# A change to a kernel

A Trainium2 kernel in Tile for eight cores. Each change is traced through the code before it is run; then its result is given, and at the end why.

## The inputs

From the reference program:

~~~python
D_MODEL = 1024
BATCH = 1
SEQ = 2048
DEPTH = 1
N_HEADS = 16
HEAD_DIM = D_MODEL // N_HEADS
N_MIXERS = 2
CHUNK = 64
LEFT_CHUNKS = 8
BAND = (LEFT_CHUNKS + 1) * CHUNK
REL_CLIP = 128
N_REL = (CHUNK - 1) + REL_CLIP + 1
Q_BLOCK = 128
D_FF = int(math.ceil(D_MODEL * 8 / 3 / 256) * 256)
N_A_LAYERS = (DEPTH + N_MIXERS - 1) // N_MIXERS
RMS_EPS = 1e-6
kernel_name = "hybrid_chunkattn_stickbreak_trunk"
_drawn_inputs = setup_float32
def setup_float32(seed: int = 0) -> dict:
    key = jax.random.key(0)
    ks = jax.random.split(key, 12)
    d, f = D_MODEL, D_FF
    nrm = lambda k, shape, fan: jax.random.normal(k, shape, jnp.float32) * (fan ** -0.5)
    gain = lambda k: 1.0 + 0.02 * jax.random.normal(k, (DEPTH, d), jnp.float32)
    return {
        "x": jax.random.normal(ks[0], (BATCH, SEQ, d), jnp.float32),
        "g_pre_mix": gain(ks[1]),
        "g_post_mix": gain(ks[2]),
        "w_qkv": nrm(ks[3], (DEPTH, d, 3 * d), d),
        "w_o": nrm(ks[4], (DEPTH, d, d), d),
        "rel_bias": 0.5 * jax.random.normal(ks[5], (N_A_LAYERS, N_HEADS, N_REL), jnp.float32),
        "g_pre_ffn": gain(ks[6]),
        "g_post_ffn": gain(ks[7]),
        "w_gate": nrm(ks[8], (DEPTH, d, f), d),
        "w_up": nrm(ks[9], (DEPTH, d, f), d),
        "w_down": nrm(ks[10], (DEPTH, f, d), f),
    }
def setup_float32(seed=0):
    import zlib
    import numpy as np
    out = dict(_drawn_inputs(seed))
    spreads = {}
    factors = {'g_post_mix': 3.414, 'g_pre_ffn': 3.305, 'g_post_ffn': 4.957}
    for name, (base, spread) in spreads.items():
        noise = np.random.default_rng([zlib.crc32(name.encode()), seed]).standard_normal(out[name].shape)
        drawn = base * np.exp(spread * noise) if base else spread * noise
        out[name] = __import__('jax').numpy.asarray(drawn.astype(out[name].dtype))
    for name, factor in factors.items():
        out[name] = (out[name] * factor).astype(out[name].dtype)
    return out
def setup_inputs():
    return {k: jnp.asarray(v).astype(jnp.bfloat16) for k, v in setup_float32(0).items()}
~~~

## The kernel

This version passes the check below. Parts that the changes do not touch are left out, as marked.

~~~python
import numpy as np
import concourse.bass as bass
import concourse.tile as tile
from concourse import mybir
from concourse.libnrt import (
    PhysicalAddress,
    get_dma_mask_from_physical,
    logical_to_physical_core_id,
)
BF = mybir.dt.bfloat16
F32 = mybir.dt.float32
ACT = mybir.ActivationFunctionType
ALU = mybir.AluOpType
EPS = 1e-6
H = 16
FF = 2816
NF = 22
FORCE = 0
def input_shard_spec():
    return {"x": (None, ("core_a", "core_b", "hbm"), None)}
def _peer(arm, r):
    lg = arm.logical - arm.logical % 8 + r
    me = logical_to_physical_core_id(arm.logical, arm.node_id_4, trn_type="TRN2")
    phys = logical_to_physical_core_id(lg, arm.node_id_4, trn_type="TRN2")
    pa = PhysicalAddress.from_phys(phys)
    return dict(
        pid=pa.pnc,
        routing_id=pa.rid,
        dma_engine_mask=get_dma_mask_from_physical(me, phys),
    )
def _inc(arm, src):
    lg = arm.logical - arm.logical % 8 + src
    me = logical_to_physical_core_id(arm.logical, arm.node_id_4, trn_type="TRN2")
    phys = logical_to_physical_core_id(lg, arm.node_id_4, trn_type="TRN2")
    return bin(get_dma_mask_from_physical(phys, me)).count("1")
def kernel(tc, ins, outs):
# ... lines 37 to 39 left out
    GROUPS = [list(range(8))]
    POOL, SP = mybir.EngineType.Pool, mybir.EngineType.SP
    from contextlib import ExitStack
    es = ExitStack()
    with es:
        sb = es.enter_context(tc.sbuf_pool(name="sb", bufs=1))
        dr = es.enter_context(
            tc.tile_pool(name="dr", bufs=1, space=bass.MemoryType.DRAM)
        )
        ps = es.enter_context(tc.psum_pool(name="ps", bufs=1))
        def T(name, shape, dtype, offset):
            return sb.tile(shape, dtype, name=name, offset=offset)
        WK, WV, WQ, WO, GA, UP, REST = 0, 16384, 32768, 49152, 65536, 110592, 155648
        cur = [REST]
        def R(name, shape, dtype):
            n = int(np.prod(shape[1:])) * (2 if dtype == BF else 4)
            o = cur[0]
            cur[0] += (n + 31) // 32 * 32
            t = T(name, shape, dtype, o)
            return t
        wk = T("wk", [128, 8, 1024], BF, WK)
        wv = T("wv", [128, 8, 1024], BF, WV)
        wq = T("wq", [128, 8, 1024], BF, WQ)
        wo = T("wo", [128, 8, 1024], BF, WO)
        x_sb = R("x_sb", [128, 2, 1024], BF)
        act0_off = cur[0]
        cur[0] += 5632
        hT = T("hT", [128, 8, 256], BF, act0_off)
        x2 = [x_sb[:, i, :] for i in range(2)]
        gpm = R("gpm", [128, 1024], BF)
        qbd_off = cur[0]
        qbd = R("qbd", [128, 2, 8, 2, 128], BF)
        kt_own = R("kt_own", [128, 8, 256], BF)
# ... lines 73 to 76 left out
        eb = R("eb", [128, H, 2, 128], BF)
        ident = R("ident", [128, 128], BF)
        anti = R("anti", [128, 128], BF)
        gT = R("gT", [128, 16], F32)
# ... lines 81 to 86 left out
        def after(inst, *others):
            for o in others:
                tc.add_manual_dep(
                    inst.ins, o.ins.name,
                    mybir.DependencyInfo(mybir.DependencyClass.Sync, mybir.DependencyReason.DATA),
                    reason="bound the loads in flight",
                )
        def in_order(inst, other):
            tc.add_manual_dep(
                inst.ins, other.ins.name,
                mybir.DependencyInfo(mybir.DependencyClass.NoSync, mybir.DependencyReason.DATA),
                reason="issue the loads in this order",
            )
        stream = []
        def load(dst, src, ahead=4, behind=None):
            d = nc.sync.dma_start(out=dst, in_=src)
            if stream:
                in_order(d, stream[-1])
            if behind is None and len(stream) >= ahead:
                behind = stream[-ahead]
            if behind is not None:
                after(d, behind)
            stream.append(d)
            return d
        rb = T("rb", [H, 192], BF, GA)
        ext = T("ext", [H, 384], BF, GA + 512)
        nb = T("nb", [H, 1], F32, GA + 2048)
        graw = T("graw", [16, 128], BF, GA + 4096)
        x_v = x_d[0].rearrange("(t p) c -> p t c", p=128)
        wqkv_v = wqkv_d[0].rearrange("(k p) c -> p k c", p=128)
        nc.sync.dma_start(out=x_sb[:, 0, :], in_=x_v[:, 0, :])
        nc.scalar.dma_start(out=x_sb[:, 1, :], in_=x_v[:, 1, :])
        nc.sync.dma_start(
            out=graw[0:8, :], in_=ins["g_pre_mix"][0].rearrange("(a b) -> a b", b=128)
        )
        nc.scalar.dma_start(
            out=graw[8:16, :], in_=ins["g_pre_ffn"][0].rearrange("(a b) -> a b", b=128)
        )
        for k0 in range(0, 8, 2):
            load(wk[:, k0 : k0 + 2, :], wqkv_v[:, k0 : k0 + 2, 1024:2048], 99)
        nc.gpsimd.dma_start(out=rb[:], in_=ins["rel_bias"][0])
        warm = T("warm", [128, 128], BF, UP + 4096)
        nc.vector.memset(warm[:], 0.0)
        nc.vector.memset(mhalf, -0.5)
        nc.vector.memset(kt_halo[:], 0.0)
        nc.gpsimd.memset(ext[:], 1.0)
        wps = ps.tile([128, 128], F32, name="wps", tag="acc", bufs=2)
        for _ in range(23):
            nc.tensor.matmul(wps[:], lhsT=warm[:], rhs=warm[:], start=True, stop=True)
        nc.gpsimd.memset(anti[:], 0.0)
        nc.gpsimd.affine_select(
            out=anti[:], in_=anti[:], compare_op=ALU.not_equal, fill=1.0, base=-127,
            pattern=[[1, 128]], channel_multiplier=1,
        )
        nc.gpsimd.memset(ident[:], 0.0)
        nc.gpsimd.affine_select(
            out=ident[:], in_=ident[:], compare_op=ALU.not_equal, fill=1.0, base=0,
            pattern=[[-1, 128]], channel_multiplier=1,
        )
        nc.gpsimd.memset(v_halo[:, 1], 0.0)
        nstat = [0]
        rstd_last = []
        def st_col():
            c = nstat[0]
            nstat[0] += 1
            return stat[:, c : c + 1]
        def rstd_of(last, first=None):
            r, e = st_col(), st_col()
            if first is None:
                nc.gpsimd.tensor_scalar(e, last, EPS, None, ALU.add)
            else:
                f = st_col()
                nc.gpsimd.tensor_scalar(f, first, EPS, None, ALU.add)
                nc.gpsimd.tensor_tensor(e, last, f, ALU.add)
            rstd_last[:] = [nc.gpsimd.tensor_tensor(r, e, mhalf, ALU.pow)]
            return r
        sq = [T(f"sq{t}", [128, 1024], BF, UP + 2048 * t) for t in range(2)]
        dg = [T(f"dg{t}", [128, 128], F32, UP + 4608 + 512 * t) for t in range(2)]
        ones = T("ones", [128, 128], F32, UP + 5632)
        nc.vector.memset(ones[:], 1.0)
        ms = [st_col(), st_col()]
        nc.scalar.activation(sq[0][:], x_sb[:, 0, :], ACT.Square, scale=1.0 / 32, accum_out=ms[0])
        tps = {}
        for t in range(2):
            tt = ps.tile([128, 2, 4, 128], F32, name="tp", tag="st", bufs=2)
            for k0 in (0, 4):
                tps[t, k0] = tp = tt[:, k0 // 4]
                for k in range(4):
                    nc.tensor.matmul(
                        tp[:, k, :], lhsT=x_sb[:, t, (k0 + k) * 128 : (k0 + k + 1) * 128],
                        rhs=anti[:], start=True, stop=True,
                    )
            if t == 0:
                gps = ps.tile([128, 512], F32, name="gps", tag="o", bufs=2)
                nc.tensor.matmul(gps[:, 0:16], lhsT=graw[:], rhs=ident[0:16, 0:16], start=True, stop=True)
                nc.vector.tensor_copy(gT[:], gps[:, 0:16])
        for k in (0, 2):
            for t in range(2):
                dve_h = nc.vector.tensor_tensor(
                    hT[:, k : k + 2, t * 128 : (t + 1) * 128], tps[t, 0][:, k : k + 2],
                    gT[:, k : k + 2].unsqueeze(2).to_broadcast([128, 2, 128]), ALU.mult,
                )
        for t in range(2):
            for k in range(4):
                act_h = nc.scalar.activation(
                    hT[:, 4 + k, t * 128 : (t + 1) * 128], tps[t, 4][:, k], ACT.Copy,
                    scale=gT[:, 4 + k : 5 + k],
                )
        sq_1 = nc.vector.scalar_tensor_tensor(
            sq[1][:], x_sb[:, 1, :], 1.0 / 1024, x_sb[:, 1, :], ALU.mult, ALU.mult, accum_out=ms[1]
        )
        after(sq_1, dve_h)
# ... lines 199 to 203 left out
        ext_d = dr.tile([H, 384], BF, name="ext_d")
# ... lines 205 to 207 left out
        junk = T("junk", [H, 192], F32, GA + 9216)
        def count(v, lo, hi, c):
            o = junk if v.shape[0] == H else junkl
            nc.vector.scalar_tensor_tensor(o[:], v, lo, v, ALU.max, ALU.is_equal, accum_out=cnt[0 : v.shape[0], c : c + 1])
            nc.vector.scalar_tensor_tensor(o[:], v, hi, v, ALU.min, ALU.is_equal, accum_out=cnt[0 : v.shape[0], c + 1 : c + 2])
        one = st_col()
        nc.gpsimd.memset(one, 1.0)
        for k0 in range(0, 8, 2):
# ... lines 216 to 226 left out
        kacc = [ps.tile([128, 2, 256], F32, name="kacc", tag="acc", bufs=2)[:] for j in range(2)]
        kacc2 = ps.tile([128, 2, 2, 256], F32, name="kacc", tag="st", bufs=2)
        kacc += [kacc2[:, 0], kacc2[:, 1]]
        for k0 in range(0, 8, 2):
# ... lines 231 to 236 left out
        rps = ps.tile([128, 512], F32, name="rps", tag="o", bufs=2)
# ... lines 238 to 250 left out
        va = ps.tile([128, 2, 512], F32, name="va", tag="st", bufs=2)
        for n in range(2):
            vacc[0, n] = va[:, n]
            vacc[1, n] = ps.tile([128, 512], F32, name="va", tag="acc", bufs=2)[:]
        for k0 in range(0, 8, 2):
# ... lines 256 to 272 left out
        pieces = []
# ... lines 274 to 277 left out
        ) as cc:
            for arm in tc.SwitchCoreId([POOL], n=256):
                rank = arm.logical % 8
                if rank == 7:
                    cc.wait_entry_barrier(synchronizes=[kt_halo[:], v_halo[:]])
                for i, (own, _, slot) in enumerate(pieces):
                    for d in (1, 2):
# ... lines 285 to 288 left out
                for i, (_, _, slot) in enumerate(pieces):
                    inc = sum(_inc(arm, rank - d) for d in (1, 2) if rank - d >= 0)
                    if inc:
                        cc.wait_inc(
                            cc.sems[i], inc, acquire=[slot(0), slot(1)], expected_ns=(5000, 7000)[i]
                        )
        PB = [
# ... lines 296 to 298 left out
        OT = T("OT", [128, 8, 128], BF, WK + 12288)
# ... lines 300 to 304 left out
        def q_proj(m):
            qa = ps.tile([128, 512], F32, name="qa", tag="acc", bufs=2)
            for k in range(8):
                nc.tensor.matmul(
                    qa[:, 0:256], lhsT=wq[:, k, m * 128 : (m + 1) * 128], rhs=hT[:, k, :],
                    start=(k == 0), stop=(k == 7),
                )
            qv = qa[:, 0:256].rearrange("p (t q) -> p t q", q=128)[:, :, ::-1]
            rv = rbc[:].rearrange("p (t q) -> p t q", q=128)[:, :, ::-1]
            last = nc.vector.scalar_tensor_tensor(qbd[:, :, m, 0, :], qv, 0.125, rv, ALU.mult, ALU.mult)
            return last
        def kt_tile(i, m):
            if i < 4:
                return kt_halo[:, i // 2, m, (i % 2) * 128 : (i % 2 + 1) * 128]
            return kt_own[:, m, (i - 4) * 128 : (i - 3) * 128]
        def v_tile(i, h):
            if i < 4:
                return v_halo[:, i // 2, i % 2, h, :]
            return v_own[:, i - 4, h, :]
        npb = [0]
        pbuf = {}
        def scores(qt, m):
            pair = PB[npb[0] // 2 % 5]
            npb[0] += 1
            P = pbuf[qt, m] = pair[:, m % 2]
            half = [slice(0, 64), slice(64, 128)]
            s = ps.tile([128, 2, 4, 128], F32, name="s", tag="st", bufs=2)
# ... lines 332 to 342 left out
            s = ps.tile([128, 2, 4, 128], F32, name="s", tag="st", bufs=2)
# ... lines 344 to 353 left out
        def bias(qt, m, *behind):
            P = pbuf[qt, m]
            ebv = eb[:, 2 * m : 2 * m + 2, ::-1, :].rearrange("p h t q -> p t h q")
            after(nc.vector.tensor_tensor(P[:, 3:5], P[:, 3:5], ebv, ALU.mult), *behind)
        ops = {}
        on_done = {}
        def pv(qt, m):
            P = pbuf[qt, m]
            if m % 2 == 0:
                ops[qt] = ps.tile([128, 4, 65], F32, name="o", tag="acc" if qt and m >= 4 else "o", bufs=2)
# ... lines 364 to 378 left out
        def out_steps(qt, On, OT, mg, tag="acc", behind=None):
            for half in range(2):
                tp = ps.tile([128, 4, 128], BF, name="tpo", tag=tag, bufs=2)
# ... lines 382 to 387 left out
            for n in range(2):
                ma = ps.tile([128, 512], F32, name="ma", tag="acc", bufs=2)
# ... lines 390 to 417 left out
            nc.vector.tensor_scalar(h2[:], x2[qt], r2, None, ALU.mult)
        def out_proj(*args):
            for _ in out_steps(*args):
                pass
        def ffn_in(qt, tag="acc"):
            for half in range(2):
                tp2 = ps.tile([128, 4, 128], BF, name="tp2", tag=tag, bufs=2)
                for k in range(4):
                    nc.tensor.transpose(tp2[:, k, :], h2[:, (4 * half + k) * 128 : (4 * half + k + 1) * 128], ident[:])
                nc.vector.tensor_tensor(
                    h2T[qt][:, 4 * half : 4 * half + 4], tp2[:],
                    gT[:, 8 + 4 * half : 12 + 4 * half].unsqueeze(2).to_broadcast([128, 4, 128]), ALU.mult,
                )
        nth = [0]
        def ffn_up(rt, j):
            if j % 2:
                a = ps.tile([128, 2, 2, 128], F32, name="gu", tag="acc", bufs=2)
            else:
                a = ps.tile([128, 2, 2, 2, 128], F32, name="gu", tag="st", bufs=2)[:, 0]
            for gi, w in enumerate((wg, wu)):
                for c in range(2):
                    f = 2 * j + c
                    for k in range(8):
                        nc.tensor.matmul(
                            a[:, gi, c, :], lhsT=w[:, k, f * 128 : (f + 1) * 128], rhs=h2T[rt][:, k, :],
                            start=(k == 0), stop=(k == 7),
                        )
            t = th[nth[0] % 2]
            nth[0] += 1
            nc.scalar.activation(t[:], a[:, 0], ACT.Tanh, scale=0.5)
            nc.vector.scalar_tensor_tensor(t[:], t[:], 1.0, a[:, 0], ALU.add, ALU.mult)
            nc.vector.scalar_tensor_tensor(
                act[rt][:, 2 * j : 2 * j + 2, :], t[:], 0.5, a[:, 1], ALU.mult, ALU.mult
            )
        def with_true_max():
            for t in range(2):
                nc.sync.dma_start(out=x_sb[:, t, :], in_=x_v[:, t, :])
            a0 = act[0][:].rearrange("p a b -> p (a b)")
            a1 = act[1][:].rearrange("p a b -> p (a b)")
            fon = [a0[:, 0:1024], a0[:, 1024:2048]]
            P = a0[:, 2048:2688]
            PT = a1[:, 2048:2688].rearrange("p (t q) -> p t q", q=128)
            tab = a1[:, 0:2048].rearrange("p (h t k) -> p h t k", h=8, t=2)
            frb, fext = a0[0:H, 2048:2240], a0[0:H, 2240:2624]
            rbd = ins["rel_bias"][0]
            nc.sync.dma_start(out=frb, in_=rbd)
            nc.sync.dma_start(
                out=b191[:], in_=bass.AP(rbd.tensor, rbd.offset + 191, [[0, 128], [192, H]]),
                allow_slow_non_contiguous=True,
            )
            nc.vector.tensor_copy(fext[:, 64:256], frb)
            nc.vector.tensor_copy(fext[:, 0:64], frb[:, 0:1].to_broadcast([H, 64]))
            nc.vector.tensor_copy(fext[:, 256:384], frb[:, 191:192].to_broadcast([H, 128]))
            fext_d = dr.tile([H, 384], BF, name="fext_d")
            nc.sync.dma_start(out=fext_d[:], in_=fext)
            fd = fext_d[:]
            far = stat[:, nstat[0] : nstat[0] + H]
            nstat[0] += H
            nc.vector.tensor_copy(far, b191[:])
            absent = []
            for slot in range(2):
                c = st_col()
                nc.vector.tensor_scalar(c, v_halo[:, slot, 0, 0, 64:65], -1.0, 3e38, ALU.add, ALU.mult)
                absent.append(c)
            here = st_col()
            nc.vector.memset(here, 0.0)
            ma, mb = st_col(), st_col()
            for g in range(2):
                nc.sync.dma_start(
                    out=tab, in_=bass.AP(fd.tensor, fd.offset + 384 * 8 * g, [[1, 128], [384, 8], [1, 256]])
                )
                for qt in range(2):
                    for hh in range(8):
                        h = 8 * g + hh
                        m, a = h // 2, h % 2
                        sab = ps.tile([128, 2, 4, 128], F32, name="sab", tag="st", bufs=2)
                        sa, sc = sab[:, 0], sab[:, 1]
                        for t in range(5):
                            s_t = sa[:, t] if t < 4 else sc[:, 0]
                            nc.tensor.matmul(
                                s_t, lhsT=qbd[64 * a : 64 * a + 64, qt, m, 0, :],
                                rhs=kt_tile(qt + t, m)[64 * a : 64 * a + 64], start=True, stop=True
                            )
                        for t in range(5):
                            s_t = sa[:, t] if t < 4 else sc[:, 0]
                            mk = absent[(qt + t) // 2] if qt + t < 4 else here
                            if t < 3:
                                nc.vector.tensor_scalar(s_t, s_t, far[:, h : h + 1], mk, ALU.add, ALU.add)
                            else:
                                nc.vector.scalar_tensor_tensor(s_t, s_t, mk, tab[:, hh, 4 - t], ALU.add, ALU.add)
                        nc.vector.memset(sa[64:128, 0, 64:128], -3e38)
                        nc.vector.memset(sc[0:64, 0, 0:64], -3e38)
                        nc.vector.tensor_reduce(ma, sa.rearrange("p t k -> p (t k)"), mybir.AxisListType.X, ALU.max)
                        nc.vector.tensor_reduce(mb, sc[:, 0], mybir.AxisListType.X, ALU.max)
                        nc.vector.tensor_scalar(ma, ma, mb, -1.0, ALU.max, ALU.mult)
                        nc.scalar.activation(P[:, 0:512], sa.rearrange("p t k -> p (t k)"), ACT.Exp, bias=ma)
                        nc.scalar.activation(P[:, 512:640], sc[:, 0], ACT.Exp, bias=ma)
                        pt = ps.tile([128, 8, 128], BF, name="pt", tag="acc", bufs=2)
                        for t in range(5):
                            nc.tensor.transpose(pt[:, t], P[:, t * 128 : (t + 1) * 128], ident[:])
                        nc.vector.tensor_copy(PT, pt[:, 0:5])
                        o = ps.tile([128, 4, 65], F32, name="fo", tag="acc", bufs=2)
                        for t in range(5):
                            nc.tensor.matmul(
                                o[:, 0], lhsT=PT[:, t], rhs=v_tile(qt + t, h), start=(t == 0), stop=(t == 4)
                            )
                        lv = linv[qt][:, h : h + 1]
                        nc.vector.reciprocal(lv, o[:, 0, 64:65])
                        nc.vector.tensor_scalar(fon[qt][:, h * 64 : h * 64 + 64], o[:, 0, 0:64], lv, None, ALU.mult)
            for qt in range(2):
                out_proj(
                    qt, fon[qt], a1[:, 0:1024].rearrange("p (k q) -> p k q", q=128), a1[:, 1024:2048]
                )
                ffn_in(qt)
            for qt in range(2):
                for j in range(NF // 2):
                    ffn_up(qt, j)
        def wdt(f):
            return (wd_k[:, f] if f < 8 else wd_v[:, f - 8] if f < 16 else wd_q[:, f - 16])
        order = list(range(16, NF)) + list(range(8, 16)) + list(range(8))
        def down_mms(rt, n, ya):
            for i, f in enumerate(order):
                nc.tensor.matmul(
                    ya[:], lhsT=act[rt][:, f, :], rhs=wdt(f)[:, n * 512 : (n + 1) * 512],
                    start=(i == 0), stop=(i == NF - 1),
                )
        def ffn_down(rt, ya_done=None):
            parts = []
            for n in range(2):
                sl = slice(n * 512, (n + 1) * 512)
                if n == 0 and ya_done is not None:
                    ya = ya_done
                else:
                    ya = ps.tile([128, 512], F32, name="ya", tag="acc", bufs=2)
                    down_mms(rt, n, ya)
                c = st_col()
                nc.scalar.activation(junk3[:, sl], ya[:], ACT.Square, scale=1.0 / 32, accum_out=c)
                nc.vector.tensor_tensor(yg[:, sl], ya[:], gpf[:, sl], ALU.mult)
                parts.append(c)
            r = rstd_of(parts[1], parts[0])
            for n in range(2):
                sl = slice(n * 512, (n + 1) * 512)
                nc.vector.scalar_tensor_tensor(oo0[:, sl], yg[:, sl], r, x2[rt][:, sl], ALU.mult, ALU.add)
        ARMS = [POOL, SP]
        def gather_first(cc):
            out_v = out[0].rearrange("(r t p) c -> p r t c", t=2, p=128)
            for arm in tc.SwitchCoreId(ARMS, n=256):
                rank = arm.logical % 8
                if rank:
                    cc.remote_dma(recv0[:, rank], oo0[:], remote_sem=cc.sems[rank % 2], **_peer(arm, 0))
                else:
                    cc.wait_entry_barrier(synchronizes=[recv0[:, 1:]] + [g[:] for g in recv1])
                    nc.sync.dma_start(out=out_v[:, 0, 0], in_=oo0[:])
                    for first in (2, 1):
                        cc.wait_inc(
                            cc.sems[first % 2], sum(_inc(arm, s) for s in range(first, 8, 2)),
                            acquire=[recv0[:, first::2]],
                        )
                        for s in range(first, 8, 2):
                            nc.sync.dma_start(out=out_v[:, s, 0], in_=recv0[:, s])
        def down_pieces(cc):
            for w in (2, 4):
                step = 128 // w
                nc.vector.tensor_tensor(
                    pair[w][:].rearrange("p (a b) -> p a b", a=w),
                    ident[:, 0:step].unsqueeze(1).to_broadcast([128, w, step]),
                    ident[:, step : 2 * step].unsqueeze(1).to_broadcast([128, w, step]), ALU.add,
                )
                for i in range(2, w):
                    nc.vector.tensor_tensor(
                        pair[w][:].rearrange("p (a b) -> p a b", a=w), pair[w][:].rearrange("p (a b) -> p a b", a=w),
                        ident[:, i * step : (i + 1) * step].unsqueeze(1).to_broadcast([128, w, step]), ALU.add,
                    )
            rps2 = ps.tile([128, 512], F32, name="rps2", tag="o", bufs=2)
            def finish(i, w, ya):
                nw = 1024 // w
                c, e, r = (late[:, 3 * i + j : 3 * i + j + 1] for j in range(3))
                nc.tensor.matmul(rps2[:, i : i + 1], lhsT=pair[w][:], rhs=c, start=True, stop=True)
                nc.scalar.activation(e, rps2[:, i : i + 1], ACT.Sqrt, bias=eps[:], scale=1.0)
                nc.vector.tensor_tensor(yg[:, 0:nw], ya[:, 0:nw], gpfc[w][:], ALU.mult)
                nc.vector.reciprocal(r, e)
                nc.vector.scalar_tensor_tensor(oo1[i][:], yg[:, 0:nw], r, x2c[i][:], ALU.mult, ALU.add)
                gather_piece(cc, i, pieces1[i][0], w)
            before = None
            for i, (q0, w) in enumerate(pieces1):
                nr, nw = 128 // w, 1024 // w
                ya = ps.tile([128, 512], F32, name="ya", tag="acc", bufs=2)
                for j, f in enumerate(order):
                    if j == 6 and before:
                        finish(*before)
                    for n in range(w):
                        nc.tensor.matmul(
                            ya[nr * n : nr * n + nr, 0:nw], lhsT=act[1][:, f, q0 : q0 + nr],
                            rhs=wdt(f)[:, n * nw : (n + 1) * nw], start=(j == 0), stop=(j == NF - 1),
                            tile_position=(0, nr * n),
                        )
                nc.scalar.activation(
                    junk3[:, 0:nw], ya[:, 0:nw], ACT.Square, scale=1.0 / 32, accum_out=late[:, 3 * i : 3 * i + 1]
                )
                before = (i, w, ya)
            finish(*before)
        def gather_piece(cc, i, q0, w):
            nr, nw = 128 // w, 1024 // w
            rows = out[0].rearrange("(s q) c -> s q c", s=8)[:, 128 + q0 : 128 + q0 + nr, :]
            got = recv1[i]
            even_odd = cc.sems[2 * i + 2 : 2 * i + 4]
            for arm in tc.SwitchCoreId(ARMS, n=256):
                rank = arm.logical % 8
                if rank and w == 2:
                    cc.remote_dma(got[:, rank], oo1[i][:], remote_sem=even_odd[rank % 2], **_peer(arm, 0))
                elif rank:
                    b, g = rank // 2, rank % 2
                    for n in range(w):
                        cc.remote_dma(
                            got[nr * b : nr * b + nr, g, n * nw : (n + 1) * nw], oo1[i][nr * n : nr * n + nr],
                            remote_sem=even_odd[rank % 2], **_peer(arm, 0),
                        )
                else:
                    nc.sync.dma_start(out=rows[0].rearrange("q (n c) -> n q c", n=w), in_=oo1[i][:])
                    for first in (2, 1):
                        block = got[:, first::2] if w == 2 else got[nr * (first // 2) : 128, first % 2]
                        cc.wait_inc(
                            even_odd[first % 2],
                            sum(_inc(arm, s) for s in range(first, 8, 2)) * (1 if w == 2 else w),
                            acquire=[block],
                        )
                        if w == 2:
                            for n in range(w):
                                nc.sync.dma_start(
                                    out=rows[first::2, :, n * nw : (n + 1) * nw].rearrange("s q c -> q s c"),
                                    in_=block[nr * n : nr * n + nr],
                                )
                        else:
                            nc.sync.dma_start(out=rows[first::2], in_=block)
        q_proj(0)
        q_proj(1)
        scores(0, 0)
        q_last = q_proj(2)
        wo_v = wo_d[0].rearrange("(k p) c -> p k c", p=128)
        for k0 in (0, 4):
            after(load(wo[:, k0 : k0 + 4], wo_v[:, k0 : k0 + 4], 99), q_last)
        load(gpm[:], ins["g_post_mix"][0].partition_broadcast(128), 99)
        g_v = ins["w_gate"][0].rearrange("(k p) c -> p k c", p=128)
        u_v = ins["w_up"][0].rearrange("(k p) c -> p k c", p=128)
        for c0 in range(0, FF, 352):
            load(wg[:, :, c0 : c0 + 352], g_v[:, :, c0 : c0 + 352])
            load(wu[:, :, c0 : c0 + 352], u_v[:, :, c0 : c0 + 352])
        for m in range(1, 6):
            scores(0, m)
# ... lines 667 to 669 left out
        for m in range(8):
            bias(0, m, q_last)
            nc.gpsimd.memset(pbuf[0, m][0:64, 4, :, 0:64], 0.0)
        h2 = T("h2", [128, 1024], BF, WQ + 12288)
        h2T = [T("h2T0", [128, 8, 128], BF, WQ + 14336), None]
        act = [T("act0", [128, NF, 128], BF, act0_off), None]
        d_v = ins["w_down"][0].rearrange("(f p) c -> p f c", p=128)
        wd_q = T("wd_q", [128, 6, 1024], BF, WQ)
        for f in range(0, 6, 2):
            load(wd_q[:, f : f + 2], d_v[:, 16 + f : 18 + f])
        steps = out_steps(0, On[:], OT[:], mg[:], behind=(1, 3))
        for m in range(4):
# ... lines 682 to 691 left out
        for _ in range(3):
# ... lines 693 to 700 left out
        for _ in steps:
            pass
        for _ in range(1 + 6):
            next(steps1)
        ffn_in(0, "o")
        for _ in steps1:
# ... lines 707 to 713 left out
        for f in range(0, 8, 2):
            load(wd_v[:, f : f + 2], d_v[:, 8 + f : 10 + f])
        wd_k = T("wd_k", [128, 8, 1024], BF, WK)
        for f in range(0, 8, 2):
            load(wd_k[:, f : f + 2], d_v[:, f : f + 2])
        act[1] = T("act1", [128, NF, 128], BF, eb_off)
        ffn_up(0, 9)
        ffn_up(0, 10)
        count(linv[0][:], 1e-25, 1e10, 0)
        count(linv[1][:], 1e-25, 1e10, 2)
        fps = ps.tile([128, 512], F32, name="fps", tag="o", bufs=2)
        nc.tensor.matmul(fps[0:1, 0:6], lhsT=one, rhs=cnt[:], start=True, stop=True)
        tot = st_col()
        nc.vector.tensor_reduce(tot[0:1], fps[0:1, 0:6], mybir.AxisListType.X, ALU.add)
        nc.vector.tensor_scalar(flag[:], tot[0:1], float(4 * 128 * H + 2 * 192 * H + FORCE), None, ALU.not_equal)
        for j in range(NF // 2):
            ffn_up(1, j)
        ya_first = ps.tile([128, 512], F32, name="ya_first", tag="o", bufs=2)
        down_mms(0, 0, ya_first)
        unsafe = nc.values_load(flag[0:1, 0:1], min_val=0, max_val=1)
        with tc.If(unsafe == 1, preferred_fallthrough_block=True):
            with_true_max()
            down_mms(0, 0, ya_first)
        recv0 = T("recv0", [128, 8, 1024], BF, WO)
        gpf = T("gpf", [128, 1024], BF, qbd_off + 5632)
        load(gpf[:], ins["g_post_ffn"][0].partition_broadcast(128), 99)
        oo0 = T("oo0", [128, 1024], BF, qbd_off + 7680)
        yg = T("yg", [128, 1024], BF, qbd_off + 11776)
        junk3 = T("junk3", [128, 1024], BF, qbd_off + 13824)
        pieces1 = ((0, 2), (64, 4), (96, 4))
        recv1 = [
            T("recv1_0", [128, 8, 512], BF, GA), T("recv1_1", [128, 2, 1024], BF, GA + 8192),
            T("recv1_2", [128, 2, 1024], BF, GA + 12288),
        ]
        x2c = [T(f"x2c{i}", [128, 1024 // w], BF, UP + 1024 * i) for i, (_, w) in enumerate(pieces1)]
        oo1 = [T(f"oo1_{i}", [128, 1024 // w], BF, UP + 3072 + 1024 * i) for i, (_, w) in enumerate(pieces1)]
        gpfc = {w: T(f"gpfc{w}", [128, 1024 // w], BF, UP + 6144 + 512 * w) for w in (2, 4)}
        pair = {w: T(f"pair{w}", [128, 128], F32, UP + 9216 + 256 * w) for w in (2, 4)}
        late = T("late", [128, 10], F32, UP + 10752)
        eps = T("eps", [128, 1], F32, UP + 10816)
        gpfd = ins["g_post_ffn"][0]
        for i, (q0, w) in enumerate(pieces1):
            nr, nw = 128 // w, 1024 // w
            if i < 2:
                load(gpfc[w][:], bass.AP(gpfd.tensor, gpfd.offset, [[nw, w], [0, nr], [1, nw]]), 99)
            for n in range(w):
                load(x2c[i][nr * n : nr * n + nr], x_sb[q0 : q0 + nr, 1, n * nw : (n + 1) * nw], 99)
        nc.vector.memset(eps[:], EPS)
        nc.scalar.activation(late[:, 9:10], eps[:], ACT.Sqrt)
        ffn_down(0, ya_first)
        with tc.collective(
            replica_groups=GROUPS, shared_outs=[recv0[:, 1:]] + [g[:] for g in recv1], sems=8,
            alternate_barrier_sems=True,
        ) as cc:
            gather_first(cc)
            down_pieces(cc)
        assert nstat[0] <= 79, nstat[0]
~~~

## The check

Each version is built for the chip and then run in the instruction-level simulator with its race detector on. The run must end, and the outputs must be finite and agree with the reference within bounds. A version can fail by a data race, a semaphore race, a deadlock, NaN or inf, wrong values, a read of memory that it has not written, or a refusal by the build. The simulator fills memory that was never written with NaN and refuses most reads of bytes that still belong to an earlier tile. Tile gives a tile its slot at its first write; tiles of one tag take their slots in the order in which the code first writes them, while other ready work may be reordered; a deadlock over slots is found when the kernel is built.

## Change 1, to the kernel above

~~~diff
--- before.py
+++ after.py
@@ -524,6 +524,8 @@
                         lv = linv[qt][:, h : h + 1]
                         nc.vector.reciprocal(lv, o[:, 0, 64:65])
                         nc.vector.tensor_scalar(fon[qt][:, h * 64 : h * 64 + 64], o[:, 0, 0:64], lv, None, ALU.mult)
+            for k0 in (0, 4):
+                nc.sync.dma_start(out=wo[:, k0 : k0 + 4], in_=wo_v[:, k0 : k0 + 4])
             for qt in range(2):
                 out_proj(
                     qt, fon[qt], a1[:, 0:1024].rearrange("p (k q) -> p k q", q=128), a1[:, 1024:2048]
@@ -535,105 +537,74 @@
         def wdt(f):
             return (wd_k[:, f] if f < 8 else wd_v[:, f - 8] if f < 16 else wd_q[:, f - 16])
         order = list(range(16, NF)) + list(range(8, 16)) + list(range(8))
-        def down_mms(rt, n, ya):
-            for i, f in enumerate(order):
-                nc.tensor.matmul(
-                    ya[:], lhsT=act[rt][:, f, :], rhs=wdt(f)[:, n * 512 : (n + 1) * 512],
-                    start=(i == 0), stop=(i == NF - 1),
-                )
-        def ffn_down(rt, ya_done=None):
-            parts = []
-            for n in range(2):
-                sl = slice(n * 512, (n + 1) * 512)
-                if n == 0 and ya_done is not None:
-                    ya = ya_done
-                else:
-                    ya = ps.tile([128, 512], F32, name="ya", tag="acc", bufs=2)
-                    down_mms(rt, n, ya)
-                c = st_col()
-                nc.scalar.activation(junk3[:, sl], ya[:], ACT.Square, scale=1.0 / 32, accum_out=c)
-                nc.vector.tensor_tensor(yg[:, sl], ya[:], gpf[:, sl], ALU.mult)
-                parts.append(c)
-            r = rstd_of(parts[1], parts[0])
-            for n in range(2):
-                sl = slice(n * 512, (n + 1) * 512)
-                nc.vector.scalar_tensor_tensor(oo0[:, sl], yg[:, sl], r, x2[rt][:, sl], ALU.mult, ALU.add)
-        ARMS = [POOL, SP]
-        def gather_first(cc):
-            out_v = out[0].rearrange("(r t p) c -> p r t c", t=2, p=128)
-            for arm in tc.SwitchCoreId(ARMS, n=256):
-                rank = arm.logical % 8
-                if rank:
-                    cc.remote_dma(recv0[:, rank], oo0[:], remote_sem=cc.sems[rank % 2], **_peer(arm, 0))
-                else:
-                    cc.wait_entry_barrier(synchronizes=[recv0[:, 1:]] + [g[:] for g in recv1])
-                    nc.sync.dma_start(out=out_v[:, 0, 0], in_=oo0[:])
-                    for first in (2, 1):
-                        cc.wait_inc(
-                            cc.sems[first % 2], sum(_inc(arm, s) for s in range(first, 8, 2)),
-                            acquire=[recv0[:, first::2]],
-                        )
-                        for s in range(first, 8, 2):
-                            nc.sync.dma_start(out=out_v[:, s, 0], in_=recv0[:, s])
-        def down_pieces(cc):
+        pieces = ((0, 0, 2), (0, 64, 2), (1, 0, 2), (1, 64, 4), (1, 96, 4))
+        def prep():
             for w in (2, 4):
-                step = 128 // w
-                nc.vector.tensor_tensor(
-                    pair[w][:].rearrange("p (a b) -> p a b", a=w),
-                    ident[:, 0:step].unsqueeze(1).to_broadcast([128, w, step]),
-                    ident[:, step : 2 * step].unsqueeze(1).to_broadcast([128, w, step]), ALU.add,
-                )
-                for i in range(2, w):
-                    nc.vector.tensor_tensor(
-                        pair[w][:].rearrange("p (a b) -> p a b", a=w), pair[w][:].rearrange("p (a b) -> p a b", a=w),
-                        ident[:, i * step : (i + 1) * step].unsqueeze(1).to_broadcast([128, w, step]), ALU.add,
+                nr, nw = 128 // w, 1024 // w
+                load(gpfc[w], bass.AP(gpfd.tensor, gpfd.offset, [[nw, w], [0, nr], [1, nw]]), 99)
+            for i, (rt, q0, w) in enumerate(pieces):
+                nr, nw = 128 // w, 1024 // w
+                for n in range(w):
+                    load(x2c[i][nr * n : nr * n + nr, :], x_sb[q0 : q0 + nr, rt, n * nw : (n + 1) * nw], 99)
+        def down_mms(i, ya, before=None):
+            rt, q0, w = pieces[i]
+            nr, nw = 128 // w, 1024 // w
+            for j, f in enumerate(order):
+                if j == 6 and before:
+                    before()
+                for n in range(w):
+                    nc.tensor.matmul(
+                        ya[nr * n : nr * n + nr, 0:nw], lhsT=act[rt][:, f, q0 : q0 + nr],
+                        rhs=wdt(f)[:, n * nw : (n + 1) * nw], start=(j == 0), stop=(j == NF - 1),
+                        tile_position=(0, nr * n),
                     )
-            rps2 = ps.tile([128, 512], F32, name="rps2", tag="o", bufs=2)
-            def finish(i, w, ya):
+        def down_pieces(cc, ya):
+            sums = ps.tile([128, 512], F32, name="sums", tag="o", bufs=2)
+            def square(i, ya):
+                nw = 1024 // pieces[i][2]
+                nc.scalar.activation(
+                    junk3[:, 0:nw], ya[:, 0:nw], ACT.Square, scale=1.0 / 32, accum_out=late[:, 3 * i : 3 * i + 1]
+                )
+            def finish(i, ya):
+                w = pieces[i][2]
                 nw = 1024 // w
                 c, e, r = (late[:, 3 * i + j : 3 * i + j + 1] for j in range(3))
-                nc.tensor.matmul(rps2[:, i : i + 1], lhsT=pair[w][:], rhs=c, start=True, stop=True)
-                nc.scalar.activation(e, rps2[:, i : i + 1], ACT.Sqrt, bias=eps[:], scale=1.0)
-                nc.vector.tensor_tensor(yg[:, 0:nw], ya[:, 0:nw], gpfc[w][:], ALU.mult)
+                nc.tensor.matmul(sums[:, i : i + 1], lhsT=pair[w][:], rhs=c, start=True, stop=True)
+                nc.scalar.activation(e, sums[:, i : i + 1], ACT.Sqrt, bias=eps[:], scale=1.0)
+                nc.vector.tensor_tensor(yg[:, 0:nw], ya[:, 0:nw], gpfc[w], ALU.mult)
                 nc.vector.reciprocal(r, e)
-                nc.vector.scalar_tensor_tensor(oo1[i][:], yg[:, 0:nw], r, x2c[i][:], ALU.mult, ALU.add)
-                gather_piece(cc, i, pieces1[i][0], w)
-            before = None
-            for i, (q0, w) in enumerate(pieces1):
-                nr, nw = 128 // w, 1024 // w
-                ya = ps.tile([128, 512], F32, name="ya", tag="acc", bufs=2)
-                for j, f in enumerate(order):
-                    if j == 6 and before:
-                        finish(*before)
-                    for n in range(w):
-                        nc.tensor.matmul(
-                            ya[nr * n : nr * n + nr, 0:nw], lhsT=act[1][:, f, q0 : q0 + nr],
-                            rhs=wdt(f)[:, n * nw : (n + 1) * nw], start=(j == 0), stop=(j == NF - 1),
-                            tile_position=(0, nr * n),
-                        )
-                nc.scalar.activation(
-                    junk3[:, 0:nw], ya[:, 0:nw], ACT.Square, scale=1.0 / 32, accum_out=late[:, 3 * i : 3 * i + 1]
-                )
-                before = (i, w, ya)
-            finish(*before)
-        def gather_piece(cc, i, q0, w):
+                nc.vector.scalar_tensor_tensor(mine[i], yg[:, 0:nw], r, x2c[i], ALU.mult, ALU.add)
+                gather_piece(cc, i)
+            for i in range(len(pieces)):
+                square(i, ya)
+                if i + 1 < len(pieces):
+                    nxt = ps.tile([128, 512], F32, name="ya", tag="acc", bufs=2)
+                    down_mms(i + 1, nxt, lambda: finish(i, ya))
+                    ya = nxt
+                else:
+                    finish(i, ya)
+        def gather_piece(cc, i):
+            rt, q0, w = pieces[i]
             nr, nw = 128 // w, 1024 // w
-            rows = out[0].rearrange("(s q) c -> s q c", s=8)[:, 128 + q0 : 128 + q0 + nr, :]
-            got = recv1[i]
-            even_odd = cc.sems[2 * i + 2 : 2 * i + 4]
-            for arm in tc.SwitchCoreId(ARMS, n=256):
+            rows = out[0].rearrange("(s q) c -> s q c", s=8)[:, 128 * rt + q0 : 128 * rt + q0 + nr, :]
+            got = recv[i]
+            even_odd = cc.sems[2 * i : 2 * i + 2]
+            for arm in tc.SwitchCoreId([POOL, SP], n=256):
                 rank = arm.logical % 8
                 if rank and w == 2:
-                    cc.remote_dma(got[:, rank], oo1[i][:], remote_sem=even_odd[rank % 2], **_peer(arm, 0))
+                    cc.remote_dma(got[:, rank], mine[i], remote_sem=even_odd[rank % 2], **_peer(arm, 0))
                 elif rank:
                     b, g = rank // 2, rank % 2
                     for n in range(w):
                         cc.remote_dma(
-                            got[nr * b : nr * b + nr, g, n * nw : (n + 1) * nw], oo1[i][nr * n : nr * n + nr],
+                            got[nr * b : nr * b + nr, g, n * nw : (n + 1) * nw], mine[i][nr * n : nr * n + nr],
                             remote_sem=even_odd[rank % 2], **_peer(arm, 0),
                         )
                 else:
-                    nc.sync.dma_start(out=rows[0].rearrange("q (n c) -> n q c", n=w), in_=oo1[i][:])
+                    if i == 0:
+                        cc.wait_entry_barrier(synchronizes=into)
+                    if w == 4:
+                        nc.sync.dma_start(out=rows[0].rearrange("q (n c) -> n q c", n=w), in_=mine[i])
                     for first in (2, 1):
                         block = got[:, first::2] if w == 2 else got[nr * (first // 2) : 128, first % 2]
                         cc.wait_inc(
@@ -644,8 +615,8 @@
                         if w == 2:
                             for n in range(w):
                                 nc.sync.dma_start(
-                                    out=rows[first::2, :, n * nw : (n + 1) * nw].rearrange("s q c -> q s c"),
-                                    in_=block[nr * n : nr * n + nr],
+                                    out=rows[first % 2 :: 2, :, n * nw : (n + 1) * nw].rearrange("s q c -> q s c"),
+                                    in_=got[nr * n : nr * n + nr, first % 2 :: 2],
                                 )
                         else:
                             nc.sync.dma_start(out=rows[first::2], in_=block)
@@ -717,6 +688,11 @@
         for f in range(0, 8, 2):
             load(wd_k[:, f : f + 2], d_v[:, f : f + 2])
         act[1] = T("act1", [128, NF, 128], BF, eb_off)
+        wo_f = wo[:].rearrange("p k c -> p (k c)")
+        x2c = [wo_f[:, 512 * i : 512 * i + 1024 // w] for i, (_, _, w) in enumerate(pieces)]
+        gpfc = {w: wo_f[:, 3072 + 256 * w : 3072 + 256 * w + 1024 // w] for w in (2, 4)}
+        gpfd = ins["g_post_ffn"][0]
+        prep()
         ffn_up(0, 9)
         ffn_up(0, 10)
         count(linv[0][:], 1e-25, 1e10, 0)
@@ -729,42 +705,38 @@
         for j in range(NF // 2):
             ffn_up(1, j)
         ya_first = ps.tile([128, 512], F32, name="ya_first", tag="o", bufs=2)
-        down_mms(0, 0, ya_first)
+        down_mms(0, ya_first)
         unsafe = nc.values_load(flag[0:1, 0:1], min_val=0, max_val=1)
         with tc.If(unsafe == 1, preferred_fallthrough_block=True):
             with_true_max()
-            down_mms(0, 0, ya_first)
-        recv0 = T("recv0", [128, 8, 1024], BF, WO)
-        gpf = T("gpf", [128, 1024], BF, qbd_off + 5632)
-        load(gpf[:], ins["g_post_ffn"][0].partition_broadcast(128), 99)
-        oo0 = T("oo0", [128, 1024], BF, qbd_off + 7680)
-        yg = T("yg", [128, 1024], BF, qbd_off + 11776)
-        junk3 = T("junk3", [128, 1024], BF, qbd_off + 13824)
-        pieces1 = ((0, 2), (64, 4), (96, 4))
-        recv1 = [
-            T("recv1_0", [128, 8, 512], BF, GA), T("recv1_1", [128, 2, 1024], BF, GA + 8192),
-            T("recv1_2", [128, 2, 1024], BF, GA + 12288),
-        ]
-        x2c = [T(f"x2c{i}", [128, 1024 // w], BF, UP + 1024 * i) for i, (_, w) in enumerate(pieces1)]
-        oo1 = [T(f"oo1_{i}", [128, 1024 // w], BF, UP + 3072 + 1024 * i) for i, (_, w) in enumerate(pieces1)]
-        gpfc = {w: T(f"gpfc{w}", [128, 1024 // w], BF, UP + 6144 + 512 * w) for w in (2, 4)}
-        pair = {w: T(f"pair{w}", [128, 128], F32, UP + 9216 + 256 * w) for w in (2, 4)}
-        late = T("late", [128, 10], F32, UP + 10752)
-        eps = T("eps", [128, 1], F32, UP + 10816)
-        gpfd = ins["g_post_ffn"][0]
-        for i, (q0, w) in enumerate(pieces1):
-            nr, nw = 128 // w, 1024 // w
-            if i < 2:
-                load(gpfc[w][:], bass.AP(gpfd.tensor, gpfd.offset, [[nw, w], [0, nr], [1, nw]]), 99)
-            for n in range(w):
-                load(x2c[i][nr * n : nr * n + nr], x_sb[q0 : q0 + nr, 1, n * nw : (n + 1) * nw], 99)
+            prep()
+            down_mms(0, ya_first)
+        late = T("late", [128, 16], F32, UP + 4096)
+        eps = T("eps", [128, 1], F32, UP + 4160)
         nc.vector.memset(eps[:], EPS)
-        nc.scalar.activation(late[:, 9:10], eps[:], ACT.Sqrt)
-        ffn_down(0, ya_first)
+        nc.scalar.activation(late[:, 15:16], eps[:], ACT.Sqrt)
+        pair = {w: T(f"pair{w}", [128, 128], F32, UP + 4192 + 256 * w) for w in (2, 4)}
+        for w in (2, 4):
+            pw = pair[w][:].rearrange("p (a b) -> p a b", a=w)
+            for i in range(1, w):
+                nr = 128 // w
+                nc.vector.tensor_tensor(
+                    pw, ident[:, 0:nr].unsqueeze(1).to_broadcast([128, w, nr]) if i == 1 else pw,
+                    ident[:, i * nr : (i + 1) * nr].unsqueeze(1).to_broadcast([128, w, nr]), ALU.add,
+                )
+        yg = T("yg", [128, 512], BF, UP)
+        junk3 = T("junk3", [128, 512], BF, UP + 1024)
+        mine, recv, into = [], [], []
+        for i, (_, _, w) in enumerate(pieces):
+            if w == 2:
+                recv.append(T(f"recv{i}", [128, 8, 512], BF, GA + 8192 * i))
+                mine.append(recv[i][:, 0])
+                into.append(recv[i][:, 1:])
+            else:
+                recv.append(T(f"recv{i}", [128, 2, 1024], BF, GA + 8192 * i - 4096 * (i == 4)))
+                mine.append(T(f"mine{i}", [128, 256], BF, UP + 2048 + 512 * i)[:])
+                into.append(recv[i][:])
         with tc.collective(
-            replica_groups=GROUPS, shared_outs=[recv0[:, 1:]] + [g[:] for g in recv1], sems=8,
-            alternate_barrier_sems=True,
+            replica_groups=GROUPS, shared_outs=into, sems=2 * len(pieces), alternate_barrier_sems=True
         ) as cc:
-            gather_first(cc)
-            down_pieces(cc)
-        assert nstat[0] <= 79, nstat[0]
+            down_pieces(cc, ya_first)
~~~

### Trace

1. Hunks in diff order.
 - `with_true_max`: adds two `nc.sync.dma_start` loads of `wo` from `wo_v` before `out_proj`.
 - The old `down_mms`, `ffn_down`, `gather_first`, `down_pieces` and `gather_piece` go. The new forms use five `pieces`, `prep()`, and PSUM tile `sums` under tag "o". Each `ya` after the first is under "acc", and `gather_piece(cc, i)` takes sems 2i and 2i+1.
 - The gather's store for w == 2 reads `got[..., first % 2 :: 2]`, own slot included.
 - After `act[1]`: `wo_f`, `x2c` and `gpfc` become views of `wo`, and `prep()` is called.
 - Tail: `down_mms(0, ya_first)`, and `prep()` again inside the If. New fixed-offset tiles are `late`, `eps`, `pair`, `yg`, `junk3`, `recv{i}` and `mine{i}`. The collective takes 10 sems.

2. Does the `wo` reload under the If have its source name and order? `wo_v = wo_d[0].rearrange(...)` runs before the call of `with_true_max()`. The reload is needed because `prep()` has overwritten parts of `wo`. It and the second `prep()` access the same tile `wo`, so Tile tracks the write after read. With `FORCE = 0` the body should not be taken on these inputs. Parts of `out_steps` are left out, but any reader of `wo` in it follows the reload in program order.

3. Do the views inside `wo` overlap? Each partition has 8·1024 = 8192 elements. `x2c[i]` starts at 512·i: 0..512, 512..1024, 1024..1536, 1536..1792, 2048..2304. `gpfc[2]` is 3584..4096 and `gpfc[4]` is 4096..4352. All are disjoint and in range, and the rearrange only flattens contiguous free dims.

4. Who writes `x2c` and `gpfc` before `finish` reads them? `prep()` loads w=2: `[[512,2],[0,64],[1,512]]`, 128 rows by 512; and w=4: `[[256,4],[0,32],[1,256]]`. For piece 0, rows 0:64 and 64:128 come from `x_sb[0:64, 0, 0:512]` and `[..., 512:1024]`. For piece 4, four blocks of 32 rows come from `x_sb[96:128, 1, 256n:256n+256]`. The call follows the exhausted `steps` and `steps1`, so the printed order puts `x_sb` after the projections. `load(..., 99)` adds a Sync edge only from the 99th load on. About 42 earlier loads plus 16 plus 16 is 74, so only issue order is added.

5. Are the matmul shapes right? Piece 0: w=2, nr=64, nw=512, `ya[64n:64n+64, 0:512]`, `lhsT=act[0][:, f, 0:64]`, tile columns 0 and 64. Piece 2 takes `act[1][:, f, 0:64]`; piece 4 has nr=32, nw=256 and columns 0, 32, 64, 96. The Trainium skill's PSUM page states that `first_mm` clears the bank only on the quadrants written, so the groups of one `ya` are independent. The column start agrees with the output's start partition.

6. Does the lambda finish the right piece? At i=0, `down_mms(1, nxt, lambda: finish(i, ya))` calls `before()` at j == 6, still inside the call. `i` is 0 and `ya` is `ya_first`, because `ya = nxt` comes afterwards. At i=2 it finishes piece 2 with piece 2's bank. At i=4 the else branch calls `finish(4, ya)` directly.

7. Can the PSUM slots run out? Tag "o" has two: `fps`, then `ya_first`, then `sums` first written in `finish(0)`. `fps` is last read by the reduce that feeds `flag`, long before. Under "acc", `nxt` of piece 3 needs the slot of piece 1's `ya`, whose last reader is in `finish(1)`, emitted during piece 2's matmuls. That closes without a cycle.

8. Gather indices: for w=2 and first=2, `rows[0::2]` has four rows of ranks 0, 2, 4, 6 and `got[64n:64n+64, 0::2]` has four slots; first=1 takes 1, 3, 5, 7. Slot 0 is `mine[i] = recv[i][:, 0]`, written locally, and `into` leaves it out. Sems: i=4 uses 8 and 9 of ten. The wait counts match: one DMA per source for w=2, w DMAs for w=4.

9. Receive space from GA: `recv0`, `recv1`, `recv2` of 8192 bytes at 0, 8192, 16384; `recv3` 4096 bytes at 24576..28672; `recv4` at 32768−4096 = 28672..32768. All lie below UP at 45056 bytes past GA, with no overlap.

10. Small tiles from UP, in bytes:
 - `yg` 0..1024, `junk3` 1024..2048.
 - `late` 16·4 = 64 bytes: 4096..4160; columns reach 3·4+2 = 14, and 15 is the warm-up.
 - `eps` 4160..4164.
 - `pair[2]` 4192+512 = 4704..5216; `pair[4]` 5216..5728.
 - `mine3` at 2048+512·3 = 3584..4096.
 - `mine4` at 2048+512·4 = 4096..4608.
 So `mine4` lies on all of `late` and `eps`. Are their lives disjoint?

11. Follow that. `late` is first written by `nc.scalar.activation(late[:, 15:16], eps[:], ACT.Sqrt)`, before any piece finishes, and takes its bytes there. `mine4` gets its place only at its first write, which is in `finish(4)`: `nc.vector.scalar_tensor_tensor(mine[i], yg[:, 0:nw], r, x2c[i], ...)` with i=4. There `r` is `late[:, 14:15]`. That instruction writes `mine4` and reads `late`.

12. Tile releases a tile only after all its accessors. The release of `late` therefore depends on that very instruction, while the instruction must first obtain bytes 4096..4608, which `late` still holds. It waits on itself. No reordering helps: `late` must be written earlier, since `square(4, ...)` and `reciprocal(r, e)` fill columns 12 and 14 that lead to it. `eps` is not the obstacle, as its last reader, the Sqrt of `finish(4)`, comes earlier.

13. Does the same happen to `mine3`? It ends at 4096, exactly where `late` begins, so it is clear. `mine0` to `mine2` lie in the `recv` tiles. Only the last piece is caught.

14. Weighing: the loads into `wo`, the PSUM tags, the lambda and the gather all close on printed lines. The overlap of `mine4` with `late` is certain on every schedule, on every core, and independent of the data. The scheduler should meet a tile whose space is never freed and report a deadlock when the kernel is built. The release rule puts the cycle first. The forecast is a deadlock.

Verdict before the run: it deadlocks (chance of passing: 4 in 100).

### Result

The version deadlocked.

~~~text
concourse.bass_interp.DeadlockException: Deadlock detected!
Tile mine4_5286 (needed by I-7927, InstTensorScalarPtr from kernel.py::576) is waiting for a slot of tag 'offset=114688 bytes=512 bufs=1 align_bytes=32' of pool 'sb' (bufs=1); live tiles on the bytes of that tag's free slots: late_5268.
If tiles on the same bytes must be live at the same time, give one of them other bytes, for example with offset= or a larger ring window.
Core 0, ins I-7928, BassTileSwitchBlock from kernel.py::592 deadlocked waiting for instruction I-7927, InstTensorScalarPtr from kernel.py::576 to complete in instruction I-7928
Core 0, ins I-8987, BassTilePoolBoundary (release boundary of pool sb) from kernel.py::44 deadlocked waiting for instruction I-8700, InstDMACopy from kernel.py::622 to complete in instruction I-8987
Core 0, ins I-8987, BassTilePoolBoundary (release boundary of pool sb) from kernel.py::44 deadlocked waiting for instruction I-8373, InstRemoteDMAHostgenTriggerAnt from kernel.py::599 to complete in instruction I-8987
Core 0, ins I-8987, BassTilePoolBoundary (release boundary of pool sb) from kernel.py::44 deadlocked waiting for instruction I-8046, InstRemoteDMAHostgenTriggerAnt from kernel.py::599 to complete in instruction I-8987
Core 0, ins I-8987, BassTilePoolBoundary (release boundary of pool sb) from kernel.py::44 deadlocked waiting for instruction I-8300, InstDMACopy from kernel.py::607 to complete in instruction I-8987
Core 0, ins I-8987, BassTilePoolBoundary (release boundary of pool sb) from kernel.py::44 deadlocked waiting for instruction I-7973, InstRemoteWaitInc from kernel.py::610 to complete in instruction I-8987
Core 0, ins I-8987, BassTilePoolBoundary (releas
~~~

## Trying a fix

Steps 10 to 12 found this fault: `mine4_5286` asks for 512 bytes at offset 114688, which is `UP + 4096`, while `late_5268` lives there and I-7927 reads its column 14. The repair gives `mine4` bytes clear of `late` and `eps`; `UP + 2048` to `UP + 3584` has no tile in this tail.

~~~diff
--- before.py
+++ after.py
@@ -735,5 +735,5 @@
             else:
                 recv.append(T(f"recv{i}", [128, 2, 1024], BF, GA + 8192 * i - 4096 * (i == 4)))
-                mine.append(T(f"mine{i}", [128, 256], BF, UP + 2048 + 512 * i)[:])
+                mine.append(T(f"mine{i}", [128, 256], BF, UP + 512 + 512 * i)[:])
                 into.append(recv[i][:])
         with tc.collective(
~~~

With the new base, `mine3` takes UP+2048 to UP+2560 and `mine4` UP+2560 to UP+3072, after `junk3` and below `late` at UP+4096, so the last write no longer needs bytes of a tile that it reads. No space total grows. The remaining risk is a fault that the build had not reached: `prep()` inside the If, the ten semaphores or the gather. Those close on the printed lines, so a pass is likely. Chance of passing: 84 in 100.

The patched version passed the check.

The run confirms that the new base removes the deadlock and that the check finds nothing behind it; it was no run on a chip. The patch cures the fault for the check and gives up nothing of the change. "Those close on the printed lines" is too wide: when `prep()` may run also rests on left-out lines. Moving `late` and `eps` to start at `UP + 4608` would be another place to mend, untried.

## Why change 1 failed

The deciding rule is the stated one on slots: a tile takes its place at its first write, and a place is freed only after every accessor of the tile that holds it. An instruction that first writes one tile and reads another on the same bytes therefore waits for itself. Before the change `late` stood at `UP + 10752`, clear of `oo1_2`, which ended at `UP + 5632`.

On a chip. The build stops while the instructions are being ordered, so no program exists and nothing reaches a chip.

The trace in hindsight. The forecast was right, and by the real cause. Steps 10 to 12 decided it.

Step 4 is false in "a Sync edge only from the 99th load on": `len(stream) >= ahead` is tested before the append, so the edge begins with the 100th load. Its conclusion holds at 74. Its "About 42 earlier loads" counts 34 printed loads plus a guess at loads in left-out lines.

Step 2 leans on the left-out lines of `out_steps`, and step 4 on those and on the left-out lines that make `steps1` and fill the body of its last loop; the loop that exhausts `steps` is printed. Step 14 is therefore false in saying that the loads into `wo` close on printed lines. The message confirms step 12's remark on `eps`: only `late` is named live. The patched version settles for the check the doubts closed in steps 2 to 9, as far as the run executes their lines. With `FORCE = 0` the body of the If should not be taken on these inputs, so the reload of `wo` and the second `prep()` were built, but the pass does not show what they compute.

To carry over. When tiles are moved to hand-written offsets, add up each tile's bytes including the last index of a loop-placed family, and for every overlap check whether the instruction that first writes the newer tile still reads the older one, or whether any other access of the older tile can come only after that write.
